# A change to a kernel

A Trainium2 kernel in Tile for eight cores. Each change is traced through the code before it is run; then its result is given, and at the end why.

## The inputs

From the reference program:

~~~python
D_MODEL = 2048
BATCH = 1
SEQ = 256
DEPTH = 2
CHUNK = 64
N_MIXERS = 4
HEAD_DIM = 128
MIX_HEADS = D_MODEL // HEAD_DIM
DIFF_QK_DIM = HEAD_DIM // 2
Q_BLOCK = 128
N_BUCKETS = 32
BUCKET_MAX_DIST = 128
GMLP_WIDTH = D_MODEL
GMLP_BLOCK = 128
GMLP_GROUPS = MIX_HEADS
SWA_WINDOW = 128
SWA_WINDOW_CHUNKS = SWA_WINDOW // CHUNK
SWA_KV_HEADS = MIX_HEADS // 4
SSM_WIDTH = D_MODEL // 2
SSM_GROUP = 16
SSM_GROUPS = SSM_WIDTH // SSM_GROUP
SSM_STATE = 64
MEM_LEN = 256
MEM_HEADS = 4
MEM_WIDTH = MEM_HEADS * HEAD_DIM
FFN_HIDDEN = ((8 * D_MODEL // 3 + 255) // 256) * 256
A_PROJ = 2 * MIX_HEADS * 2 * DIFF_QK_DIM + MIX_HEADS * HEAD_DIM
A_OUT = MIX_HEADS * HEAD_DIM
B_PROJ = 2 * GMLP_WIDTH
B_OUT = GMLP_WIDTH
C_PROJ = (MIX_HEADS + 2 * SWA_KV_HEADS) * HEAD_DIM
C_OUT = MIX_HEADS * HEAD_DIM
D_PROJ = SSM_WIDTH
D_OUT = SSM_WIDTH
EPS = 1e-6
kernel_name = 'hybrid_chunk_causal_trunk'
~~~

## The kernel

This version passes the check below.

~~~python
import numpy as np
import ml_dtypes
from contextlib import ExitStack
from concourse import mybir
import concourse.bass as bass
BF = mybir.dt.bfloat16
F32 = mybir.dt.float32
AF = mybir.ActivationFunctionType
ALU = mybir.AluOpType
AX = mybir.AxisListType
A8 = ("core_a", "core_b", "hbm")
EPS = 1e-6
T = 128
D = 2048
HID = 704
PAYO = 320
PAYX = 272
UNIT = 3072
RING = 11
NB4 = 13
def input_shard_spec():
    return {
        "mem_w_kv": (None, None, A8),
        "norm_ffn_g": (None, A8),
        "ffn_w_gate": (None, None, A8),
        "ffn_w_up": (None, None, A8),
        "ffn_w_down": (None, A8, None),
        "a_w_out": (None, None, A8),
        "b_w_out": (None, None, A8),
        "b_w_s": (None, A8, None, None),
        "b_b_s": (None, A8, None),
        "b_ln_g": (None, A8),
        "b_ln_b": (None, A8),
        "rel_bias": (None, A8),
    }
def _buckets():
    edges = [8, 12, 16, 23, 32, 46, 64, 91]
    res = []
    for rel in range(-255, 129):
        n = abs(rel)
        b = n if n < 8 else 7 + sum(n >= e for e in edges)
        res.append(b + (16 if rel > 0 else 0))
    return res
def kernel(tc, ins, outs):
    with ExitStack() as es:
        _body(tc, tc.nc, ins, outs, es)
def _body(tc, nc, ins, outs, es):
    G = [list(range(8))]
    pid = nc.partition_id()
    bf = ml_dtypes.bfloat16
    PE, ACT, DVE, POOL, SP = nc.tensor, nc.scalar, nc.vector, nc.gpsimd, nc.sync
    cst = np.zeros((128, 256), dtype=np.float32)
    cst[:, 0:128] = np.eye(128)
    cst[:, 128:256] = np.eye(128)[::-1]
    c_bf = nc.inline_tensor(cst.astype(bf), name="cmat")
    oh = np.zeros((32, 384), dtype=np.float32)
    for i, b in enumerate(_buckets()):
        oh[b, i] = 1.0
    c_oh = nc.inline_tensor(oh.astype(bf), name="onehot")
    cp = es.enter_context(tc.sbuf_pool(name="const", bufs=1))
    wp = es.enter_context(tc.sbuf_pool(name="w", bufs=1))
    ap = es.enter_context(tc.sbuf_pool(name="act", bufs=1))
    xp = es.enter_context(tc.sbuf_pool(name="xch", bufs=1))
    big = es.enter_context(tc.sbuf_pool(name="big", bufs=NB4))
    resp = es.enter_context(tc.sbuf_pool(name="res", bufs=6))
    pm = es.enter_context(tc.psum_pool(name="pm", bufs=6))
    pt = es.enter_context(tc.psum_pool(name="pt", bufs=2))
    dp = es.enter_context(tc.tile_pool(name="dram", bufs=1, space=bass.MemoryType.DRAM))
    def mmt(name="mm"):
        return pm.tile([128, 512], F32, name=name, tag="mm")
    def tpt(name="tp"):
        return pt.tile([128, 512], F32, name=name, tag="tp")
    def tptb(name="tpb"):
        return pt.tile([128, 1024], BF, name=name, tag="tp")
    def b4(name, shape=(128, D), dt=BF):
        return big.tile(list(shape), dt, name=name, tag="b4")
    def rtile(name, shape=(128, 2, 128)):
        return resp.tile(list(shape), F32, name=name, tag="res")
    def at(shape, dt, name, **kw):
        return ap.tile(list(shape), dt, name=name, **kw)
    def ct(shape, dt, name):
        return cp.tile(list(shape), dt, name=name)
    o_all = [xp.tile([128, 8, PAYO], BF, name=f"oall{h}") for h in range(2)]
    x_all = [xp.tile([128, 8, PAYX], BF, name=f"xall{h}") for h in range(2)]
    rec = [[xp.tile([128, 8, 128], BF, name=f"rec{h}{j}") for j in range(2)] for h in range(2)]
    st_all = [xp.tile([128, 8, 2], F32, name=f"st{h}") for h in range(2)]
    f_all = [t[:].rearrange("p r f -> p (r f)")[:, 0:2048].rearrange("p (r f) -> p r f", r=8) for t in o_all]
    shared = [t[:] for t in o_all + x_all + st_all + rec[0] + rec[1]]
    cc = es.enter_context(tc.collective(replica_groups=G, shared_outs=shared, sems=28))
    sems = list(cc.sems)
    es.enter_context(tc.manual_schedule())
    def allgather(dst, src):
        s = sems.pop(0)
        inc = cc.remote_dma_broadcast_einops(dst, src, remote_sem=s, repeat="R p f -> S p R f")
        cc.wait_inc(s, inc, acquire=[dst])
    def alltoall(dst, src):
        s = sems.pop(0)
        inc = cc.remote_dma_broadcast_einops(dst[:], src, remote_sem=s, rearrange="R p S f -> S p R f")
        cc.wait_inc(s, inc, acquire=[dst[:]])
    hist = []
    sync_dep = mybir.DependencyInfo(mybir.DependencyClass.Sync, mybir.DependencyReason.DATA)
    flight = {"n": 3}
    def wdma(out, in_, limit=True, gate=None):
        i = SP.dma_start(out=out, in_=in_).ins
        n = flight["n"]
        if limit and len(hist) >= n:
            tc.add_manual_dep(i, hist[-n].name, sync_dep, reason="bound the weight queue")
        if gate is not None:
            tc.add_manual_dep(i, gate.name, sync_dep, reason="let the exchange go first")
        hist.append(i)
    def unit(name):
        return wp.tile([128, UNIT], BF, name=name, tag="ring", bufs=RING)
    def load_in(src, nblk, plan, name, limit):
        v = src[:, 0:nblk * 2048].rearrange("(k p) (s c) -> p k s c", p=128, s=nblk)
        tiles, used, where = {}, {}, {}
        for u, s, a, b in plan:
            if u not in tiles:
                tiles[u], used[u] = unit(name), 0
            t, o = tiles[u], used[u]
            wdma(t[:, o * 256:(o + b - a) * 256].rearrange("p (k c) -> p k c", c=256),
                 v[:, a:b, s, bass.ds(pid * 256, 256)], limit)
            for k in range(a, b):
                where[k, s] = (t, (o + k - a) * 256)
            used[u] += b - a
            yield u, s
        def get(k, s):
            t, o = where[k, s]
            return t[:, o:o + 256]
        yield get
    def load_x(src, nblk, t, limit):
        wdma(t[:], src[:, nblk * 2048:].rearrange("(k p) c -> p k c", p=128)[:, :, bass.ds((pid // 2) * 128, 128)], limit)
    def load_out(src, name, limit=True):
        r = []
        v = src.rearrange("(k p) c -> p k c", p=128)
        for q in range(2):
            t = unit(name)
            tv = t[:, 0:2560].rearrange("p (k c) -> p k c", c=256)
            wdma(tv, v[:, q * 10:q * 10 + 10, :], limit)
            r += [tv[:, k, :] for k in range(10)]
        return r
    def load_gu(l, grp, res):
        h0, h1 = ((0, 384), (384, 704))[grp]
        w = h1 - h0
        g = ins["ffn_w_gate"][l].rearrange("(k p) c -> p k c", p=128)
        u = ins["ffn_w_up"][l].rearrange("(k p) c -> p k c", p=128)
        in_b4 = l == 1 and grp == 1
        k = 0
        while k < 16:
            n = min(3 if in_b4 else 4, 16 - k)
            t = b4(f"gub{l}") if in_b4 else unit(f"gu{l}")
            tv = t[:, 0:n * 2 * w].rearrange("p (k c) -> p k c", c=2 * w)
            wdma(tv[:, :, 0:w], g[:, k:k + n, h0:h1])
            wdma(tv[:, :, w:2 * w], u[:, k:k + n, h0:h1])
            res += [tv[:, q, :] for q in range(n)]
            k += n
            yield
    def load_down(l, gate=None):
        r = []
        s = ins["ffn_w_down"][l]
        for q in range(6):
            t = b4(f"wd{l}_{q}")
            if q == 5:
                POOL.memset(t[64:128, :], 0.0)
                wdma(t[0:64, :], s[640:704, :])
            else:
                wdma(t[:], s[q * 128:(q + 1) * 128, :], True, gate if q == 0 else None)
            r.append(t)
        return r
    xt, mt, wkv = [None, None], [None, None], [None, None]
    hT, hL, memT = [None] * 2, [None] * 2, [None] * 2
    wg, wl = [None] * 2, [None] * 2
    kshape = (128, 16, 128)
    xt[0] = b4("xt0")
    SP.dma_start(out=xt[0][:], in_=ins["x"][0, 0:128, :])
    cmat = ct([128, 256], BF, "cmat_sb")
    ACT.dma_start(out=cmat[:], in_=c_bf[:, :])
    rowsA = ct([64, 128], BF, "rowsA")
    ACT.dma_start(out=rowsA[0:32, :], in_=ins["norm_mix_g"].rearrange("l (o p) -> (l o) p", p=128))
    ACT.dma_start(out=rowsA[32:64, :], in_=ins["norm_mem_g"].rearrange("l (o p) -> (l o) p", p=128))
    ident = cmat[:, 0:128]
    jflip = cmat[:, 128:256]
    R_MEM, R_F, R_Q, R_K, R_SUB, R_MQ, R_MK, R_BS = 32, 0, 4, 5, 6, 7, 9, 11
    rowsB = ct([32, 128], BF, "rowsB")
    DVE.memset(rowsB[:], 0.0)
    lv = ct([1, 4, 64], BF, "lv")
    rb = ct([32, 2], BF, "rb")
    ohs = at([32, 384], BF, "ohs", tag="m1", bufs=5)
    small = []
    def sm(out, in_):
        small.append((out, in_))
    for r, k in ((R_Q, "a_q_norm_g"), (R_K, "a_k_norm_g")):
        sm(rowsB[r:r + 1, :].rearrange("p (a b) -> p a b", a=2), ins[k][0:1, :].unsqueeze(1).to_broadcast([1, 2, 64]))
    sm(rowsB[R_SUB:R_SUB + 1, :], ins["a_subln_g"][0:1, :])
    sm(rowsB[R_MQ:R_MQ + 2, :], ins["mem_q_norm_g"][:, :])
    sm(rowsB[R_MK:R_MK + 2, :], ins["mem_k_norm_g"][:, :])
    sm(rowsB[R_BS:R_BS + 2, :], ins["b_b_s"][0, :, :])
    sm(rowsB[R_F:R_F + 4, :], ins["norm_ffn_g"].rearrange("l (o p) -> (l o) p", p=128))
    sm(rb[:], ins["rel_bias"][:, :])
    sm(ohs[:], c_oh[:, :])
    for i, k in enumerate(("a_lambda_q1", "a_lambda_q2", "a_lambda_k1", "a_lambda_k2")):
        sm(lv[:, i, :], ins[k][0:1, :])
    def smalls(n):
        for _ in range(n):
            if small:
                o, i = small.pop(0)
                POOL.dma_start(out=o, in_=i)
    w0 = []
    for h in range(2):
        mt[h] = b4(f"mt{h}")
    wkv[0] = b4("wkv0", kshape)
    hT[0], hL[0] = b4("hT0", kshape), b4("hL0", kshape)
    memT[0], memT[1] = b4("memT0", kshape), b4("memT1", kshape)
    wg[0], wl[0] = b4("wg0", kshape), b4("wl0", kshape)
    wx0 = b4("wx0", kshape)
    xt[1] = b4("xt1")
    hT[1], hL[1] = b4("hT1", kshape), b4("hL1", kshape)
    wkv[1] = b4("wkv1", kshape)
    wg[1], wl[1] = b4("wg1", kshape), b4("wl1", kshape)
    def load_kv(l):
        wdma(wkv[l][:], ins["mem_w_kv"][l].rearrange("(k p) c -> p k c", p=128), False)
    smalls(14)
    plan0 = [(0, 0, 0, 4), (0, 1, 0, 4), (0, 2, 0, 4), (1, 0, 4, 8), (1, 1, 4, 8), (1, 2, 4, 8),
             (2, 0, 8, 16), (3, 1, 8, 16), (2, 2, 8, 12), (3, 2, 12, 16)]
    for r in load_in(ins["a_w_in"][0], 3, plan0, "win0", False):
        if r == (0, 2):
            SP.dma_start(out=xt[1][:], in_=ins["x"][0, 128:256, :])
        if r == (1, 2):
            SP.dma_start(out=mt[0][:], in_=ins["mem"][0, 0:128, :])
            SP.dma_start(out=mt[1][:], in_=ins["mem"][0, 128:256, :])
            load_kv(0)
        w0 = r
    load_x(ins["a_w_in"][0], 3, wx0, False)
    load_kv(1)
    epst = ct([128, 1], F32, "epst")
    DVE.memset(epst[:], EPS)
    mhalf = ct([128, 2], F32, "mhalf")
    DVE.memset(mhalf[:], -0.5)
    ones_b = ct([128, 128], BF, "ones_b")
    DVE.memset(ones_b[:], 1.0)
    ones_f = ct([128, 128], F32, "ones_f")
    DVE.memset(ones_f[:], 1.0)
    identf = ct([128, 128], F32, "identf")
    actb = [at([128, 6, 128], BF, f"actb{i}") for i in range(2)]
    for t in actb:
        POOL.memset(t[64:128, 5, :], 0.0)
    gvA = ct([128, 64], F32, "gvA")
    gm1 = ct([128, 2], F32, "gm1")
    gv = ct([128, 32], F32, "gv")
    gder = ct([128, 5], F32, "gder")
    def prep_a():
        DVE.tensor_copy(identf[:], ident)
        gp = tptb("gpa")
        PE.transpose(gp[:, 0:64], rowsA[:], ident[0:64, 0:64])
        DVE.tensor_copy(gvA[:], gp[:, 0:64])
    nlam = ct([128, 1], F32, "nlam")
    bias = [ct([128, 256], BF, f"bias{h}") for h in range(2)]
    bdr = dp.tile([2, 384], BF, name="bdr")
    bvec = at([2, 384], BF, "bvec", tag="m1", bufs=5)
    def prep_b():
        gp = tptb("gpb")
        PE.transpose(gp[:, 0:32], rowsB[:], ident[0:32, 0:32])
        bp = tpt("bp")
        PE.matmul(bp[0:2, 0:384], lhsT=rb[:], rhs=ohs[:], start=True, stop=True)
        DVE.tensor_copy(gv[:], gp[:, 0:32])
        ACT.activation(bvec[:], bp[0:2, 0:384], AF.Copy)
        DVE.tensor_copy(gm1[:], gvA[:, bass.ds(pid * 2 + 16, 2)])
        DVE.memset(gder[:], 0.0)
        DVE.tensor_scalar(gder[0:64, 0:1], gv[0:64, R_Q:R_Q + 1], 0.125, None, ALU.mult)
        DVE.tensor_scalar(gder[64:128, 1:2], gv[64:128, R_Q:R_Q + 1], 0.125, None, ALU.mult)
        DVE.tensor_scalar(gder[:, 2:3], gv[:, R_SUB:R_SUB + 1], 0.8, None, ALU.mult)
        DVE.tensor_scalar(gder[:, 3:5], gv[:, R_MQ:R_MQ + 2], 128.0 ** -0.5, None, ALU.mult)
    def prep_l():
        lprod = at([1, 2, 64], F32, "lprod", tag="m1", bufs=5)
        DVE.tensor_tensor(lprod[:], lv[:, 0:2, :], lv[:, 2:4, :], ALU.mult)
        lsum = at([1, 2], F32, "lsum")
        DVE.tensor_reduce(lsum[:], lprod[:], AX.X, ALU.add)
        lexp = at([1, 2], F32, "lexp")
        ACT.activation(lexp[:], lsum[:], AF.Exp)
        nlam1 = at([1, 1], F32, "nlam1")
        DVE.scalar_tensor_tensor(nlam1[:], lexp[:, 1:2], -0.2, lexp[:, 0:1], ALU.add, ALU.subtract)
        return nlam1
    def prep_c(nlam1):
        nlp = tpt("nlp")
        PE.matmul(nlp[:, 0:1], lhsT=ones_f[0:1, :], rhs=nlam1[:], start=True, stop=True)
        DVE.tensor_copy(nlam[:], nlp[:, 0:1])
    def bias_dma():
        SP.dma_start(out=bdr[:], in_=bvec[:])
        for h in range(2):
            src = bdr[h:h + 1, 0:256]
            SP.dma_start(out=bias[h][:], in_=bass.AP(src.tensor, src.offset, [[1, 128], [1, 256]]))
    def bias_mask():
        for h in range(2):
            POOL.memset(bias[h][64:128, 192:256], -1e30)
    def rstd_act(dst, src, scale):
        ACT.activation(dst, src, AF.Ln, scale=scale, bias=epst[:, 0:1])
        ACT.activation(dst, dst, AF.Exp, scale=-0.5)
    kvt, qzt = b4("kvt", (128, 4, 256), F32), b4("qzt", (128, 2, 2, 2, 128), F32)
    kT = [kvt[:, h, :].rearrange("p (a t) -> p a t", a=2) for h in range(2)]
    vv = [kvt[:, 2 + h, :] for h in range(2)]
    qz = [qzt[:, h] for h in range(2)]
    qx = [ct([128, 128], F32, f"qx{h}") for h in range(2)]
    toff = (pid % 2) * 64
    def tok_rstd(src, junk):
        ss = at([128, 1], F32, "ss", bufs=2)
        ACT.activation(junk, src, AF.Square, accum_out=ss[:])
        rs = at([128, 1], F32, "rs0", bufs=4)
        rstd_act(rs[:], ss[:], 1.0 / D)
        return rs
    rsx, rsm = [None, None], [None, None]
    def x_trans(h):
        rsx[h] = tok_rstd(xt[h][:], hL[h][:].rearrange("p k t -> p (k t)"))
        tps = []
        for g in range(2):
            ps = tptb("xtp")
            for k in range(8):
                PE.transpose(ps[:, k * 128:(k + 1) * 128], xt[h][:, (g * 8 + k) * 128:(g * 8 + k + 1) * 128], ident)
            tps.append(ps)
        pieces = []
        for q in range(4):
            g, o = q // 2, (q % 2) * 512
            xg = at([128, 4, 128], F32, "xgt", tag="t2", bufs=4)
            sl_ = slice(q * 4, q * 4 + 4)
            DVE.tensor_tensor(xg[:], tps[g][:, o:o + 512].rearrange("p (k t) -> p k t", t=128),
                              gvA[:, sl_].unsqueeze(2).to_broadcast([128, 4, 128]), ALU.mult)
            ACT.activation(hT[h][:, sl_, :], xg[:], AF.Copy)
            pieces.append((xg, sl_))
        for xg, sl_ in pieces:
            (DVE, POOL)[h].tensor_tensor(hL[h][:, sl_, :], xg[:], hT[h][:, sl_, :], ALU.subtract)
    ps_q, ps_v = [None, None], []
    def in_mm(h, ks):
        if ps_q[h] is None:
            ps_q[h] = mmt("qk")
            ps_v.append(mmt("vx"))
        pv = ps_v[h][:, 0:256]
        for src, lo in ((hT, 0), (hL, 1)):
            for k in ks:
                f, e = k == 0 and lo == 0, k == 15 and lo == 1
                PE.matmul(ps_q[h][:, 0:256], lhsT=src[h][:, k, :], rhs=w0(k, 0), start=f, stop=False)
                PE.matmul(ps_q[h][:, 256:512], lhsT=src[h][:, k, :], rhs=w0(k, 1), start=False, stop=e)
                if lo == 0:
                    PE.matmul(pv, lhsT=src[h][:, k, :], rhs=w0(k, 2), start=f, stop=k == 15)
    def in_mmx(h):
        for src in (hT, hL):
            for k in range(16):
                PE.matmul(ps_v[h][:, 256:384], lhsT=src[h][:, k, :], rhs=wx0[:, k, :],
                          start=src is hT and k == 0, stop=src is hL and k == 15)
    def in_norm(h):
        rs = rsx[h]
        ps1 = ps_q[h]
        sq = at([128, 512], F32, "sqq", tag="ft", bufs=3)
        ss = at([128, 8], F32, "ss9", bufs=2)
        ACT.activation(sq[:], ps1[:], AF.Square, scale=rs[:, 0:1])
        DVE.tensor_reduce(ss[:], sq[:].rearrange("p (g d) -> p g d", d=64), AX.X, ALU.add)
        r8 = at([128, 8], F32, "r9", bufs=2)
        rstd_act(r8[:], ss[:], 1.0 / 64)
        DVE.tensor_scalar(r8[:], r8[:], rs[:, 0:1], None, ALU.mult)
        qn = at([128, 512], F32, "qn", tag="ft", bufs=3)
        DVE.tensor_tensor(qn[:].rearrange("p (g d) -> p g d", d=64),
                          ps1[:].rearrange("p (g d) -> p g d", d=64),
                          r8[:].unsqueeze(2).to_broadcast([128, 8, 64]), ALU.mult)
        ACT.activation(vv[h], ps_v[h][:, 0:256], AF.Copy, scale=rs[:, 0:1])
        return qn
    def in_qt(h, qn):
        tp = tpt("qkt")
        for b in range(4):
            PE.transpose(tp[:, b * 128:(b + 1) * 128], qn[:, b * 128:(b + 1) * 128], identf[:])
        ACT.activation(kvt[:, h, :], tp[:, 256:512], AF.Copy, scale=gv[:, R_K:R_K + 1])
        for i in range(2):
            DVE.tensor_scalar(qz[h][:, :, i, :], tp[:, 0:256].rearrange("p (a t) -> p a t", t=128),
                              gder[:, i:i + 1], None, ALU.mult)
    def inx_norm(h):
        px = ps_v[h][:, 256:384]
        qn = at([128, 128], F32, "qnx", tag="m1", bufs=5)
        ss = at([128, 1], F32, "ssx", bufs=2)
        ACT.activation(qn[:], px, AF.Square, scale=rsx[h][:, 0:1], accum_out=ss[:])
        rstd_act(ss[:], ss[:], 1.0 / 128)
        DVE.tensor_scalar(qn[:], px, rsx[h][:, 0:1], ss[:, 0:1], ALU.mult, ALU.mult)
        return qn
    def qx_t(l, h, qn):
        tx = tpt("qxt")
        PE.transpose(tx[:, 0:128], qn[:], identf[:])
        DVE.tensor_scalar(qx[h][:], tx[:, 0:128], gder[:, 3 + l:4 + l], None, ALU.mult)
    def mem_sq(h):
        rsm[h] = tok_rstd(mt[h][:], (wg, wl)[h][0][:].rearrange("p k t -> p (k t)"))
    def mem_trans(h):
        for g in range(2):
            ps = tptb("mtp")
            for k in range(8):
                PE.transpose(ps[:, k * 128:(k + 1) * 128], mt[h][:, (g * 8 + k) * 128:(g * 8 + k + 1) * 128], ident)
            dst = memT[h][:, g * 8:(g + 1) * 8, :].rearrange("p k t -> p (k t)")
            DVE.tensor_copy(dst, ps[:])
    def mem_w(l, engs, qs=range(4), cpool=False):
        c = R_MEM + 16 * l
        for q in qs:
            sl_ = slice(q * 4, q * 4 + 4)
            wf = at([128, 4, 128], F32, "wf", tag="wf", bufs=2)
            eng = engs[q % 2]
            eng.tensor_tensor(wf[:], wkv[l][:, sl_, :], gvA[:, c + q * 4:c + q * 4 + 4].unsqueeze(2).to_broadcast([128, 4, 128]), ALU.mult)
            if cpool:
                POOL.tensor_copy(wg[l][:, sl_, :], wf[:])
            else:
                ACT.activation(wg[l][:, sl_, :], wf[:], AF.Copy)
            eng.tensor_tensor(wl[l][:, sl_, :], wf[:], wg[l][:, sl_, :], ALU.subtract)
    kv_dst = {0: [[x_all[0][:, :, 0:128], x_all[1][:, :, 0:128]], [x_all[0][:, :, 128:256], x_all[1][:, :, 128:256]]],
              1: [[rec[h][j][:] for j in range(2)] for h in range(2)]}
    ps_kv = [None, None]
    def mem_mm(l):
        ps_kv[l] = mmt("kvp")
        for w in (wg[l], wl[l]):
            for k in range(16):
                for h in range(2):
                    PE.matmul(ps_kv[l][:, h * 128:(h + 1) * 128], lhsT=memT[h][:, k, :], rhs=w[:, k, :],
                              start=w is wg[l] and k == 0 and h == 0, stop=w is wl[l] and k == 15 and h == 1)
    def mem_send(l):
        pf = at([128, 256], F32, "kvf", tag="m1", bufs=5)
        ph = at([128, 256], BF, "kvh")
        pl = at([128, 256], BF, "kvl")
        for h in range(2):
            DVE.tensor_scalar(pf[:, h * 128:(h + 1) * 128], ps_kv[l][:, h * 128:(h + 1) * 128], rsm[h][:, 0:1], None, ALU.mult)
        ACT.activation(ph[:], pf[:], AF.Copy)
        DVE.tensor_tensor(pl[:], pf[:], ph[:], ALU.subtract)
        if l == 0:
            allgather(x_all[0][:, :, 0:256], ph[:])
            allgather(x_all[1][:, :, 0:256], pl[:])
        else:
            for h in range(2):
                allgather(rec[h][0][:], ph[:, h * 128:(h + 1) * 128])
                allgather(rec[h][1][:], pl[:, h * 128:(h + 1) * 128])
    kmT = [ct([128, 256], F32, f"kmT{l}") for l in range(2)]
    vm = [ct([128, 256], F32, f"vm{l}") for l in range(2)]
    def mem_post(l):
        ksl = at([128, 2, 128], F32, "ksl", tag="m1", bufs=5)
        sq = at([128, 256], F32, "sqm", tag="ft", bufs=3)
        ss = at([128, 2], F32, "ssm")
        vml = vm[l][:].rearrange("p (h d) -> p h d", h=2)
        sel = lambda h, j, off: kv_dst[l][h][j][:, bass.ds((pid // 2) + off, 1), :].rearrange("p o d -> p (o d)")
        for h in range(2):
            DVE.tensor_tensor(ksl[:, h, :], sel(h, 0, 0), sel(h, 1, 0), ALU.add)
        DVE.tensor_tensor(sq[:], ksl[:].rearrange("p h d -> p (h d)"), ksl[:].rearrange("p h d -> p (h d)"), ALU.mult)
        DVE.tensor_reduce(ss[:], sq[:].rearrange("p (h d) -> p h d", h=2), AX.X, ALU.add)
        rstd_act(ss[:], ss[:], 1.0 / 128)
        for h in range(2):
            DVE.tensor_tensor(vml[:, h, :], sel(h, 0, 4), sel(h, 1, 4), ALU.add)
        kn = at([128, 2, 128], F32, "kn", tag="m1", bufs=5)
        DVE.tensor_tensor(kn[:], ksl[:], ss[:].unsqueeze(2).to_broadcast([128, 2, 128]), ALU.mult)
        return kn
    def mem_kt(l, kn):
        tp = tpt("kmt")
        for h in range(2):
            PE.transpose(tp[:, h * 128:(h + 1) * 128], kn[:, h, :], identf[:])
        DVE.tensor_scalar(kmT[l][:], tp[:, 0:256], gv[:, R_MK + l:R_MK + l + 1], None, ALU.mult)
    def cross_s(l, h):
        s = mmt("cs")
        PE.matmul(s[:, 0:256], lhsT=qx[h][:], rhs=kmT[l][:], start=True, stop=True)
        nm = at([128, 1], F32, "cnm", bufs=2)
        DVE.tensor_reduce(nm[:], s[:, 0:256], AX.X, ALU.max, negate=True)
        e = at([128, 256], F32, "ce", tag="m1", bufs=5)
        sm_ = at([128, 1], F32, "csm", bufs=2)
        ACT.activation(e[:], s[:, 0:256], AF.Exp, bias=nm[:, 0:1], accum_out=sm_[:])
        DVE.reciprocal(sm_[:], sm_[:])
        DVE.tensor_scalar(e[:], e[:], sm_[:, 0:1], None, ALU.mult)
        return e
    def cross_t(e):
        tp = tpt("cpt")
        for b in range(2):
            PE.transpose(tp[:, b * 128:(b + 1) * 128], e[:, b * 128:(b + 1) * 128], identf[:])
        pT = at([128, 256], F32, "cpT", tag="m1", bufs=5)
        ACT.activation(pT[:], tp[:, 0:256], AF.Copy)
        return pT
    def cross_o(l, pT, pay):
        o = mmt("co")
        for b in range(2):
            PE.matmul(o[:, 0:128], lhsT=vm[l][:, b * 128:(b + 1) * 128], rhs=pT[:, b * 128:(b + 1) * 128], start=(b == 0), stop=(b == 1))
        DVE.tensor_copy(pay[:, 256:320], o[:, bass.ds(toff, 64)])
    def attn_s(h, hd):
        nk = h + 1
        W = nk * 128
        s = mmt("as")
        sv = s[:, 0:2 * W].rearrange("p (i k) -> p i k", i=2)
        PE.matmul(sv, lhsT=jflip, rhs=bias[hd][:, 256 - W:256].unsqueeze(1).to_broadcast([128, 2, W]), start=True, stop=False)
        for i in range(2):
            for b in range(nk):
                PE.matmul(sv[:, i, b * 128:(b + 1) * 128], lhsT=qz[h][:, hd, i, :], rhs=kT[b][:, hd, :],
                          start=False, stop=(i == 1 and b == nk - 1))
        nm = at([128, 2], F32, "anm", bufs=2)
        sm_ = at([128, 2], F32, "asm", bufs=2)
        e = at([128, 2, 256], F32, "ae", tag="t2", bufs=4)
        DVE.tensor_reduce(nm[:], sv, AX.X, ALU.max, negate=True)
        for i in range(2):
            ACT.activation(e[:, i, 0:W], sv[:, i, :], AF.Exp, bias=nm[:, i:i + 1], accum_out=sm_[:, i:i + 1])
        return e, sm_
    def attn_c(h, hd, e, sm_):
        W = (h + 1) * 128
        DVE.reciprocal(sm_[:], sm_[:])
        DVE.tensor_scalar(e[:, 1, 0:W], e[:, 1, 0:W], sm_[:, 1:2], nlam[:, 0:1], ALU.mult, ALU.mult)
        DVE.scalar_tensor_tensor(e[:, 0, 0:W], e[:, 0, 0:W], sm_[:, 0:1], e[:, 1, 0:W], ALU.mult, ALU.add)
    def attn_t(h, hd, e, aT):
        W = (h + 1) * 128
        tp = tpt("atp")
        for b in range(h + 1):
            PE.transpose(tp[:, b * 128:(b + 1) * 128], e[:, 0, b * 128:(b + 1) * 128], identf[:])
        ACT.activation(aT[:, hd, 0:h + 1, :], tp[:, 0:W].rearrange("p (b t) -> p b t", t=128), AF.Copy)
    def attn_o(h, aT):
        o = mmt("ao")
        for hd in range(2):
            for b in range(h + 1):
                PE.matmul(o[:, hd * 128:(hd + 1) * 128], lhsT=vv[b][:, hd * 128:(hd + 1) * 128], rhs=aT[:, hd, b, :],
                          start=(b == 0), stop=(b == h))
        sq = at([128, 256], BF, "aosq")
        ACT.activation(sq[:], o[:, 0:256], AF.Square)
        return o, sq
    def attn_n(h, o, sq, pay):
        PE.matmul(o[:, 256:512], lhsT=ones_b[:], rhs=sq[:], start=True, stop=True)
        r = at([128, 256], F32, "aor", tag="ft", bufs=3)
        rstd_act(r[:], o[:, 256:512], 1.0 / 128)
        DVE.scalar_tensor_tensor(pay[:, 0:256], o[:, 0:256], gder[:, 2:3], r[:], ALU.mult, ALU.mult)
    xres = []
    def own_x():
        for h in range(2):
            ps = tptb("xop")
            for j in range(2):
                PE.transpose(ps[:, j * 128:(j + 1) * 128], xo[:, h, j * 128:(j + 1) * 128], ident)
            t = rtile(f"xres{h}")
            ACT.activation(t[:].rearrange("p j t -> p (j t)"), ps[:, 0:256], AF.Copy)
            xres.append(t)
    x1, x2 = [None, None], [None, None]
    def send_x(xn, g, dst):
        pay = at([128, PAYX], BF, "xpay", bufs=2)
        sq = at([128, 2, 128], BF, "xsq", bufs=2)
        ACT.activation(sq[:], xn[:], AF.Square)
        DVE.tensor_tensor(pay[:, 0:256].rearrange("p (j t) -> p j t", j=2), xn[:],
                          g.unsqueeze(2).to_broadcast([128, 2, 128]), ALU.mult)
        DVE.memset(pay[:, 258:PAYX], 0.0)
        def fin():
            ps = tpt("xst")
            for j in range(2):
                PE.matmul(ps[:, 0:1], lhsT=sq[:, j, :], rhs=ones_b[:, 0:1], start=(j == 0), stop=(j == 1))
            DVE.tensor_copy(pay[:, 256:257], ps[:, 0:1])
            i = DVE.tensor_tensor(pay[:, 257:258], ps[:, 0:1], pay[:, 256:257], ALU.subtract)
            allgather(dst[:], pay[:])
            return i.ins
        return fin
    def recv_rstd(src):
        ss = at([128, 1], F32, "rss", bufs=2)
        DVE.tensor_reduce(ss[:], src[:, :, 256:258], AX.XY, ALU.add)
        rs = at([128, 1], F32, "rrs", bufs=4)
        POOL.tensor_scalar(ss[:], ss[:], 1.0 / D, EPS, ALU.mult, ALU.add)
        POOL.tensor_tensor(rs[:], ss[:], mhalf[:, 0:1], ALU.pow)
        return rs
    def outproj(h, w, res):
        oa = o_all[h]
        x1[h] = rtile("x1")
        ps = mmt("op")
        for j in range(2):
            for k in range(20):
                rhs = oa[:, k // 2, (k % 2) * 128:(k % 2) * 128 + 128] if k < 16 else oa[:, 2 * (k - 16):2 * (k - 16) + 2, 256:320]
                PE.matmul(ps[:, j * 128:j * 128 + 128], lhsT=w[k][:, j * 128:(j + 1) * 128], rhs=rhs, start=(k == 0), stop=(k == 19))
            DVE.tensor_tensor(x1[h][:, j, :], ps[:, j * 128:j * 128 + 128], res[:, j, :], ALU.add)
    rsbt = [None, None]
    def up_rs(h):
        rs = recv_rstd(x_all[h])
        dg = at([128, 128], F32, "dg")
        DVE.tensor_scalar(dg[:], identf[:], rs[:, 0:1], None, ALU.mult)
        return dg
    def up_rb(h, dg):
        rp = tpt("rsbp")
        PE.matmul(rp[:, 0:128], lhsT=ones_f[:], rhs=dg[:], start=True, stop=True)
        rsbt[h] = at([128, 128], F32, "rsb", bufs=2)
        ACT.activation(rsbt[h][:], rp[:, 0:128], AF.Copy)
    def ffn(l, h, wgu, wdn):
        xa = x_all[h]
        act = actb[h]
        dg = up_rs(h)
        rhs = lambda k: xa[:, k // 2, (k % 2) * 128:(k % 2) * 128 + 128]
        rsb4 = lambda n, p0=0, p1=128: rsbt[h][p0:p1, :].unsqueeze(1).to_broadcast([p1 - p0, n, 128])
        pv = lambda ps, n: ps[:, 0:n * 128].rearrange("p (n t) -> p n t", t=128)
        def tiles(w, ps, cols):
            n = len(cols)
            for i in range(16 * n):
                k, q = i // n, i % n
                PE.matmul(ps[:, q * 128:(q + 1) * 128], lhsT=w[k][:, cols[q]:cols[q] + 128], rhs=rhs(k),
                          start=(i == 0), stop=(i == 16 * n - 1))
                if i % 16 == 15:
                    yield
        for grp in range(2):
            pg, pu = mmt("pg"), mmt("pu")
            n = (3, 2)[grp]
            w = wgu[grp]
            yield from tiles(w, pg, [0, 128, 256])
            if grp == 0:
                up_rb(h, dg)
            yield from tiles(w, pu, [384 + q * 128 for q in range(n)])
            sl = at([128, 3, 128], F32, "sl", tag="m1", bufs=5)
            us = at([128, 3, 128], F32, "us", tag="m1", bufs=5)
            gs = at([128, 3, 128], F32, "gs", tag="ft", bufs=3)
            DVE.tensor_tensor(gs[:], pv(pg, 3), rsb4(3), ALU.mult)
            ACT.activation(sl[:], gs[:], AF.Silu)
            if grp == 0:
                DVE.tensor_tensor(us[:], pv(pu, 3), rsb4(3), ALU.mult)
                DVE.tensor_tensor(act[:, 0:3, :], sl[:], us[:], ALU.mult)
            else:
                DVE.tensor_copy(us[0:64, 0, :], gs[64:128, 2, :])
                DVE.tensor_tensor(us[64:128, 0:2, :], pv(pu, 2)[0:64], rsb4(2, 0, 64), ALU.mult)
                DVE.tensor_tensor(us[0:64, 1:3, :], pv(pu, 2)[64:128], rsb4(2, 64, 128), ALU.mult)
                DVE.tensor_tensor(act[:, 3:5, :], sl[:, 0:2, :], us[:, 0:2, :], ALU.mult)
                DVE.tensor_tensor(act[0:64, 5, :], sl[0:64, 2, :], us[0:64, 2, :], ALU.mult)
            yield
        for j in range(2):
            pay = at([128, 8, 128], BF, "dpay", tag="t2", bufs=4)
            for half in range(2):
                ps = mmt("dn")
                if l == 0:
                    for q in range(4):
                        c0 = (half * 4 + q) * 256 + j * 128
                        for k in range(6):
                            PE.matmul(ps[:, q * 128:(q + 1) * 128], lhsT=wdn[k][:, c0:c0 + 128], rhs=act[:, k, :], start=(k == 0), stop=(k == 5))
                else:
                    for k in range(6):
                        wv = wdn[k][:].rearrange("p (s c) -> p s c", s=8)[:, half * 4:half * 4 + 4, j * 128:(j + 1) * 128]
                        PE.matmul(ps[:].rearrange("p (s c) -> p s c", s=4), lhsT=act[:, k, :], rhs=wv, start=(k == 0), stop=(k == 5))
                dst = pay[:, half * 4:half * 4 + 4, :].rearrange("p s t -> p (s t)")
                if half == 0:
                    ACT.activation(dst, ps[:], AF.Copy)
                else:
                    DVE.tensor_copy(dst, ps[:])
                if half == 0:
                    yield
            alltoall(rec[h][j], pay[:])
            yield
    def sum_rec(h, j, res, dst):
        s_ = at([128, 128], F32, "rsum", bufs=2)
        DVE.tensor_reduce(s_[:], rec[h][j][:].rearrange("p r t -> p t r"), AX.X, ALU.add)
        DVE.tensor_tensor(dst, s_[:], res, ALU.add)
    wsT = ct([128, 2, 128], BF, "wsT")
    wsl = ct([128, 2, 128], BF, "wsl")
    lng = ct([128, 256], BF, "lng")
    lnb = ct([128, 256], BF, "lnb")
    def gmlp_load():
        SP.dma_start(out=wsl[:], in_=ins["b_w_s"][0].rearrange("g i j -> i g j"))
        SP.dma_start(out=lng[:], in_=ins["b_ln_g"][0:1, :].to_broadcast([128, 256]))
        SP.dma_start(out=lnb[:], in_=ins["b_ln_b"][0:1, :].to_broadcast([128, 256]))
    def gmlp_prep():
        tp = tptb("wst")
        for g in range(2):
            PE.transpose(tp[:, g * 128:(g + 1) * 128], wsl[:, g, :], ident)
        DVE.tensor_copy(wsT[:].rearrange("p g t -> p (g t)"), tp[:, 0:256])
        DVE.memset(wsT[64:128, :, 0:64], 0.0)
    uu = [ct([128, 256], BF, f"uu{h}") for h in range(2)]
    vg = [ct([128, 256], F32, f"vg{h}") for h in range(2)]
    ps_u = [None, None]
    def in1_mm(h, w, wx, part):
        xa = x_all[h]
        lh = lambda k: xa[:, k // 2, (k % 2) * 128:(k % 2) * 128 + 128]
        if part == 0:
            ps_u[h] = (mmt("vx1"), mmt("uu"))
            ps1, ps2 = ps_u[h]
            for k in range(16):
                PE.matmul(ps1[:, 0:256], lhsT=lh(k), rhs=w(k, 1), start=(k == 0), stop=(k == 15))
        elif part == 1:
            ps1, ps2 = ps_u[h]
            for k in range(16):
                PE.matmul(ps1[:, 256:384], lhsT=lh(k), rhs=wx[:, k, :], start=(k == 0), stop=(k == 15))
        else:
            ps1, ps2 = ps_u[h]
            for k in range(16):
                PE.matmul(ps2[:, 0:256], lhsT=lh(k), rhs=w(k, 0), start=(k == 0), stop=(k == 15))
    def in1_v(h, rs):
        ACT.activation(vg[h][:], ps_u[h][0][:, 0:256], AF.Gelu, scale=rs[:, 0:1])
        bs = at([128, 6], F32, "bns", bufs=2)
        DVE.bn_stats(bs[:], vg[h][:])
        mv = at([128, 2], F32, "mv", bufs=2)
        DVE.bn_aggr(mv[:], bs[:])
        allgather(st_all[h][:], mv[:])
    def in1_u(h, rs):
        ACT.activation(uu[h][:], ps_u[h][1][:, 0:256], AF.Gelu, scale=rs[:, 0:1])
    def in1_q(h, rs):
        px = ps_u[h][0][:, 256:384]
        sq = at([128, 128], F32, "sqx1", tag="m1", bufs=5)
        ss = at([128, 1], F32, "ssx1", bufs=2)
        ACT.activation(sq[:], px, AF.Square, scale=rs[:, 0:1], accum_out=ss[:])
        POOL.tensor_scalar(ss[:], ss[:], 1.0 / 128, EPS, ALU.mult, ALU.add)
        POOL.tensor_tensor(ss[:], ss[:], mhalf[:, 0:1], ALU.pow)
        qn = at([128, 128], F32, "qn1", tag="m1", bufs=5)
        DVE.tensor_scalar(qn[:], px, ss[:, 0:1], rs[:, 0:1], ALU.mult, ALU.mult)
        return qn
    def gmlp_ln(h):
        st = st_all[h]
        mean = st[:, :, 0:1].rearrange("p r o -> p (r o)")
        var = st[:, :, 1:2].rearrange("p r o -> p (r o)")
        mu = at([128, 1], F32, "mu", bufs=2)
        DVE.tensor_reduce(mu[:], mean, AX.X, ALU.add)
        DVE.tensor_scalar(mu[:], mu[:], 0.125, None, ALU.mult)
        dv = at([128, 8], F32, "dv", bufs=2)
        DVE.tensor_scalar(dv[:], mean, mu[:, 0:1], None, ALU.subtract)
        DVE.tensor_tensor(dv[:], dv[:], dv[:], ALU.mult)
        DVE.tensor_tensor(dv[:], dv[:], var, ALU.add)
        vs = at([128, 1], F32, "vs", bufs=2)
        DVE.tensor_reduce(vs[:], dv[:], AX.X, ALU.add)
        POOL.tensor_scalar(vs[:], vs[:], 0.125, EPS, ALU.mult, ALU.add)
        POOL.tensor_tensor(vs[:], vs[:], mhalf[:, 0:1], ALU.pow)
        t1 = at([128, 256], F32, "gt1", tag="ft", bufs=3)
        DVE.scalar_tensor_tensor(t1[:], vg[h][:], mu[:, 0:1], lng[:], ALU.subtract, ALU.mult)
        vn = at([128, 256], BF, "vn")
        DVE.scalar_tensor_tensor(vn[:], t1[:], vs[:, 0:1], lnb[:], ALU.mult, ALU.add)
        return vn
    def gmlp_mm(h, vn):
        ps = mmt("gm")
        for g in range(2):
            PE.matmul(ps[:, g * 128:(g + 1) * 128], lhsT=wsT[:, g, :], rhs=vn[:, g * 128:(g + 1) * 128], start=True, stop=True)
        og = at([128, 256], BF, "og")
        for g in range(2):
            DVE.scalar_tensor_tensor(og[:, g * 128:(g + 1) * 128], ps[:, g * 128:(g + 1) * 128],
                                     gv[:, R_BS + g:R_BS + g + 1], uu[h][:, g * 128:(g + 1) * 128], ALU.add, ALU.mult)
        return og
    def gmlp_t(og, pay):
        tp = tptb("ogt")
        for g in range(2):
            PE.transpose(tp[:, g * 128:(g + 1) * 128], og[:, g * 128:(g + 1) * 128], ident)
        ACT.activation(pay[:, 0:256], tp[:, 0:256], AF.Copy)
    def opay():
        return at([128, PAYO], BF, "opay", bufs=2)
    def act_set(n):
        ACT.preload_act_table_set(n)
    def run(gen, n=99):
        for _ in range(n):
            if next(gen, "end") == "end":
                break
    def x2half(h):
        x2[h] = rtile("x2")
        for j in range(2):
            sum_rec(h, j, x1[h][:, j, :], x2[h][:, j, :])
        return send_x(x2[h], gm1[:, 0:2], x_all[h])
    EXPLN = "natural_log_exp_and_others"
    act_set(EXPLN)
    prep_a()
    x_trans(0)
    in_mm(0, range(0, 4))
    x_trans(1)
    in_mm(0, range(4, 8))
    mem_sq(0)
    mem_trans(0)
    in_mm(1, range(0, 4))
    mem_sq(1)
    mem_trans(1)
    prep_b()
    mem_w(0, (DVE, POOL))
    in_mm(1, range(4, 8))
    mem_mm(0)
    mem_send(0)
    load_kv(1)
    bias_dma()
    bias_mask()
    wout0 = load_out(ins["a_w_out"][0], "wout0", False)
    xo = at([128, 2, 256], BF, "xo", tag="m1", bufs=5)
    SP.dma_start(out=xo[:], in_=ins["x"][0, :, bass.ds(pid * 256, 256)].rearrange("(h t) c -> t h c", h=2))
    gmlp_load()
    wgu0 = [[], []]
    for grp in range(2):
        for _ in load_gu(0, grp, wgu0[grp]):
            pass
    in_mm(0, range(8, 16))
    qn = in_norm(0)
    nl1 = prep_l()
    in_mmx(0)
    qnx = inx_norm(0)
    in_mm(1, range(8, 10))
    prep_c(nl1)
    in_qt(0, qn)
    qx_t(0, 0, qnx)
    in_mm(1, range(10, 11))
    e00 = attn_s(0, 0)
    e01 = attn_s(0, 1)
    mem_w(1, (POOL, POOL), [0, 1, 2], True)
    kn = mem_post(0)
    attn_c(0, 0, *e00)
    attn_c(0, 1, *e01)
    in_mm(1, range(11, 14))
    mem_kt(0, kn)
    aT = at([128, 2, 2, 128], F32, "aT", tag="t2", bufs=4)
    attn_t(0, 0, e00[0], aT)
    attn_t(0, 1, e01[0], aT)
    ce = cross_s(0, 0)
    in_mm(1, range(14, 15))
    o0, sq0 = attn_o(0, aT)
    in_mm(1, range(15, 16))
    pT = cross_t(ce)
    pays = [opay(), opay()]
    attn_n(0, o0, sq0, pays[0])
    cross_o(0, pT, pays[0])
    allgather(o_all[0][:], pays[0][:])
    mem_w(1, (POOL, POOL), [3], True)
    own_x()
    qn = in_norm(1)
    in_mmx(1)
    qnx = inx_norm(1)
    mem_mm(1)
    outproj(0, wout0, xres[0])
    finA = send_x(x1[0], gv[:, R_F:R_F + 2], x_all[0])
    in_qt(1, qn)
    gateA = finA()
    qx_t(0, 1, qnx)
    mem_send(1)
    e10 = attn_s(1, 0)
    e11 = attn_s(1, 1)
    ce = cross_s(0, 1)
    attn_c(1, 0, *e10)
    attn_c(1, 1, *e11)
    kn1 = mem_post(1)
    aT = at([128, 2, 2, 128], F32, "aT", tag="t2", bufs=4)
    flight["n"] = 2
    wdn0 = load_down(0, gateA)
    fA = ffn(0, 0, wgu0, wdn0)
    run(fA, 1)
    attn_t(1, 0, e10[0], aT)
    attn_t(1, 1, e11[0], aT)
    pT = cross_t(ce)
    run(fA, 1)
    o1, sq1 = attn_o(1, aT)
    cross_o(0, pT, pays[1])
    run(fA, 1)
    attn_n(1, o1, sq1, pays[1])
    allgather(o_all[1][:], pays[1][:])
    act_set("silu_and_others")
    run(fA, 1)
    mem_kt(1, kn1)
    gmlp_prep()
    run(fA, 3)
    run(fA, 2)
    outproj(1, wout0, xres[1])
    finB = send_x(x1[1], gv[:, R_F:R_F + 2], x_all[1])
    run(fA, 3)
    finB()
    wx1 = b4("wx1", kshape)
    load_x(ins["b_w_in"][0], 2, wx1, True)
    plan1 = [(0, 1, 0, 8), (0, 1, 8, 12), (1, 1, 12, 16), (1, 0, 0, 8), (2, 0, 8, 16)]
    for r in load_in(ins["b_w_in"][0], 2, plan1, "win1", True):
        w1 = r
    wgu1 = [[], []]
    for _ in load_gu(1, 1, wgu1[1]):
        pass
    gen1 = load_gu(1, 0, wgu1[0])
    run(fA)
    fB = ffn(0, 1, wgu0, wdn0)
    run(fB, 4)
    def mixer1(h, fill, loads):
        fin = x2half(h)
        fill(2)
        fin()
        fill(1)
        loads(0)
        fill(2)
        act_set("gelu_and_others")
        rs = recv_rstd(x_all[h])
        in1_mm(h, w1, wx1, 0)
        in1_v(h, rs)
        in1_mm(h, w1, wx1, 1)
        qn = in1_q(h, rs)
        in1_mm(h, w1, wx1, 2)
        in1_u(h, rs)
        act_set("exp_and_others")
        qx_t(1, h, qn)
        fill(1)
        ce = cross_s(1, h)
        fill(1)
        pT = cross_t(ce)
        act_set("silu_and_others")
        vn = gmlp_ln(h)
        pay = opay()
        fill(1)
        cross_o(1, pT, pay)
        og = gmlp_mm(h, vn)
        fill(1)
        loads(1)
        gmlp_t(og, pay)
        allgather(o_all[h][:], pay[:])
        fill(2)
        outproj(h, late["wout1"], x2[h])
        fin = send_x(x1[h], gv[:, R_F + 2:R_F + 4], x_all[h])
        fill(1)
        fin()
        to_tok(h)
    xtok = [None, None]
    def to_tok(h):
        tp = tpt("xtk")
        for j in range(2):
            PE.transpose(tp[:, j * 128:(j + 1) * 128], x1[h][:, j, :], identf[:])
        xtok[h] = rtile("xtok", (128, 256))
        ACT.activation(xtok[h][:], tp[:, 0:256], AF.Copy)
    late = {}
    def load_late(part):
        if part == 0:
            late["wout1"] = load_out(ins["b_w_out"][0], "wout1")
            flight["n"] = 3
        for _ in range(2):
            next(gen1)
    mixer1(0, lambda n: run(fB, n), load_late)
    run(fB)
    wdn1 = load_down(1)
    fA = ffn(1, 0, wgu1, wdn1)
    run(fA, 4)
    mixer1(1, lambda n: run(fA, n), lambda p: None)
    run(fA)
    def final(h):
        fo = at([128, 256], BF, "fo", bufs=2)
        for j in range(2):
            sum_rec(h, j, xtok[h][:, j * 128:(j + 1) * 128], fo[:, j * 128:(j + 1) * 128])
        allgather(f_all[h], fo[:])
        SP.dma_start(out=outs[0][0, h * 128:(h + 1) * 128, :], in_=f_all[h].rearrange("p r f -> p (r f)"))
    fB = ffn(1, 1, wgu1, wdn1)
    run(fB, 7)
    final(0)
    run(fB)
    final(1)
~~~

## The check

Each version is built for the chip and then run in the instruction-level simulator with its race detector on. The run must end, and the outputs must be finite and agree with the reference within bounds. A version can fail by a data race, a semaphore race, a deadlock, NaN or inf, wrong values, a read of memory that it has not written, or a refusal by the build. The simulator fills memory that was never written with NaN and refuses most reads of bytes that still belong to an earlier tile. Tile gives a tile its slot at its first write; tiles of one tag take their slots in the order in which the code first writes them, while other ready work may be reordered; a deadlock over slots is found when the kernel is built.

## Change 1, to the kernel above

~~~diff
--- before.py
+++ after.py
@@ -216,8 +216,8 @@
     hT[1], hL[1] = b4("hT1", kshape), b4("hL1", kshape)
     wkv[1] = b4("wkv1", kshape)
     wg[1], wl[1] = b4("wg1", kshape), b4("wl1", kshape)
-    def load_kv(l):
-        wdma(wkv[l][:], ins["mem_w_kv"][l].rearrange("(k p) c -> p k c", p=128), False)
+    def load_kv(l, gate=None):
+        wdma(wkv[l][:], ins["mem_w_kv"][l].rearrange("(k p) c -> p k c", p=128), False, gate)
     smalls(14)
     plan0 = [(0, 0, 0, 4), (0, 1, 0, 4), (0, 2, 0, 4), (1, 0, 4, 8), (1, 1, 4, 8), (1, 2, 4, 8),
              (2, 0, 8, 16), (3, 1, 8, 16), (2, 2, 8, 12), (3, 2, 12, 16)]
@@ -418,7 +418,7 @@
         for h in range(2):
             DVE.tensor_scalar(pf[:, h * 128:(h + 1) * 128], ps_kv[l][:, h * 128:(h + 1) * 128], rsm[h][:, 0:1], None, ALU.mult)
         ACT.activation(ph[:], pf[:], AF.Copy)
-        DVE.tensor_tensor(pl[:], pf[:], ph[:], ALU.subtract)
+        i = DVE.tensor_tensor(pl[:], pf[:], ph[:], ALU.subtract)
         if l == 0:
             allgather(x_all[0][:, :, 0:256], ph[:])
             allgather(x_all[1][:, :, 0:256], pl[:])
@@ -426,6 +426,7 @@
             for h in range(2):
                 allgather(rec[h][0][:], ph[:, h * 128:(h + 1) * 128])
                 allgather(rec[h][1][:], pl[:, h * 128:(h + 1) * 128])
+        return i.ins
     kmT = [ct([128, 256], F32, f"kmT{l}") for l in range(2)]
     vm = [ct([128, 256], F32, f"vm{l}") for l in range(2)]
     def mem_post(l):
@@ -435,12 +436,12 @@
         vml = vm[l][:].rearrange("p (h d) -> p h d", h=2)
         sel = lambda h, j, off: kv_dst[l][h][j][:, bass.ds((pid // 2) + off, 1), :].rearrange("p o d -> p (o d)")
         for h in range(2):
-            DVE.tensor_tensor(ksl[:, h, :], sel(h, 0, 0), sel(h, 1, 0), ALU.add)
-        DVE.tensor_tensor(sq[:], ksl[:].rearrange("p h d -> p (h d)"), ksl[:].rearrange("p h d -> p (h d)"), ALU.mult)
+            POOL.tensor_tensor(ksl[:, h, :], sel(h, 0, 0), sel(h, 1, 0), ALU.add)
+        POOL.tensor_tensor(sq[:], ksl[:].rearrange("p h d -> p (h d)"), ksl[:].rearrange("p h d -> p (h d)"), ALU.mult)
         DVE.tensor_reduce(ss[:], sq[:].rearrange("p (h d) -> p h d", h=2), AX.X, ALU.add)
         rstd_act(ss[:], ss[:], 1.0 / 128)
         for h in range(2):
-            DVE.tensor_tensor(vml[:, h, :], sel(h, 0, 4), sel(h, 1, 4), ALU.add)
+            POOL.tensor_tensor(vml[:, h, :], sel(h, 0, 4), sel(h, 1, 4), ALU.add)
         kn = at([128, 2, 128], F32, "kn", tag="m1", bufs=5)
         DVE.tensor_tensor(kn[:], ksl[:], ss[:].unsqueeze(2).to_broadcast([128, 2, 128]), ALU.mult)
         return kn
@@ -457,6 +458,8 @@
         e = at([128, 256], F32, "ce", tag="m1", bufs=5)
         sm_ = at([128, 1], F32, "csm", bufs=2)
         ACT.activation(e[:], s[:, 0:256], AF.Exp, bias=nm[:, 0:1], accum_out=sm_[:])
+        return e, sm_
+    def cross_n(e, sm_):
         DVE.reciprocal(sm_[:], sm_[:])
         DVE.tensor_scalar(e[:], e[:], sm_[:, 0:1], None, ALU.mult)
         return e
@@ -746,8 +749,9 @@
     mem_w(0, (DVE, POOL))
     in_mm(1, range(4, 8))
     mem_mm(0)
-    mem_send(0)
-    load_kv(1)
+    gate0 = mem_send(0)
+    nl1 = prep_l()
+    load_kv(1, gate0)
     bias_dma()
     bias_mask()
     wout0 = load_out(ins["a_w_out"][0], "wout0", False)
@@ -759,73 +763,70 @@
         for _ in load_gu(0, grp, wgu0[grp]):
             pass
     in_mm(0, range(8, 16))
+    prep_c(nl1)
+    in_mmx(0)
     qn = in_norm(0)
-    nl1 = prep_l()
-    in_mmx(0)
     qnx = inx_norm(0)
     in_mm(1, range(8, 10))
-    prep_c(nl1)
     in_qt(0, qn)
     qx_t(0, 0, qnx)
     in_mm(1, range(10, 11))
+    kn = mem_post(0)
     e00 = attn_s(0, 0)
     e01 = attn_s(0, 1)
-    mem_w(1, (POOL, POOL), [0, 1, 2], True)
-    kn = mem_post(0)
+    mem_w(1, (POOL, POOL), [0, 1], True)
+    mem_kt(0, kn)
+    in_mm(1, range(11, 12))
+    ce = cross_s(0, 0)
     attn_c(0, 0, *e00)
     attn_c(0, 1, *e01)
-    in_mm(1, range(11, 14))
-    mem_kt(0, kn)
+    ce = cross_n(*ce)
+    in_mm(1, range(12, 14))
     aT = at([128, 2, 2, 128], F32, "aT", tag="t2", bufs=4)
     attn_t(0, 0, e00[0], aT)
     attn_t(0, 1, e01[0], aT)
-    ce = cross_s(0, 0)
     in_mm(1, range(14, 15))
+    pT = cross_t(ce)
     o0, sq0 = attn_o(0, aT)
     in_mm(1, range(15, 16))
-    pT = cross_t(ce)
     pays = [opay(), opay()]
+    cross_o(0, pT, pays[0])
     attn_n(0, o0, sq0, pays[0])
-    cross_o(0, pT, pays[0])
     allgather(o_all[0][:], pays[0][:])
-    mem_w(1, (POOL, POOL), [3], True)
+    mem_w(1, (POOL, POOL), [2, 3], True)
     own_x()
+    in_mmx(1)
     qn = in_norm(1)
-    in_mmx(1)
     qnx = inx_norm(1)
-    mem_mm(1)
+    in_qt(1, qn)
+    qx_t(0, 1, qnx)
     outproj(0, wout0, xres[0])
-    finA = send_x(x1[0], gv[:, R_F:R_F + 2], x_all[0])
-    in_qt(1, qn)
-    gateA = finA()
-    qx_t(0, 1, qnx)
-    mem_send(1)
+    gateA = send_x(x1[0], gv[:, R_F:R_F + 2], x_all[0])()
     e10 = attn_s(1, 0)
     e11 = attn_s(1, 1)
     ce = cross_s(0, 1)
     attn_c(1, 0, *e10)
     attn_c(1, 1, *e11)
-    kn1 = mem_post(1)
-    aT = at([128, 2, 2, 128], F32, "aT", tag="t2", bufs=4)
+    ce = cross_n(*ce)
     flight["n"] = 2
     wdn0 = load_down(0, gateA)
     fA = ffn(0, 0, wgu0, wdn0)
-    run(fA, 1)
-    attn_t(1, 0, e10[0], aT)
+    run(fA, 4)
+    attn_t(1, 0, e10[0], aT := at([128, 2, 2, 128], F32, "aT", tag="t2", bufs=4))
     attn_t(1, 1, e11[0], aT)
     pT = cross_t(ce)
     run(fA, 1)
     o1, sq1 = attn_o(1, aT)
     cross_o(0, pT, pays[1])
-    run(fA, 1)
+    mem_mm(1)
     attn_n(1, o1, sq1, pays[1])
     allgather(o_all[1][:], pays[1][:])
+    mem_send(1)
+    kn1 = mem_post(1)
     act_set("silu_and_others")
-    run(fA, 1)
+    run(fA, 4)
     mem_kt(1, kn1)
     gmlp_prep()
-    run(fA, 3)
-    run(fA, 2)
     outproj(1, wout0, xres[1])
     finB = send_x(x1[1], gv[:, R_F:R_F + 2], x_all[1])
     run(fA, 3)
@@ -860,7 +861,7 @@
         act_set("exp_and_others")
         qx_t(1, h, qn)
         fill(1)
-        ce = cross_s(1, h)
+        ce = cross_n(*cross_s(1, h))
         fill(1)
         pT = cross_t(ce)
         act_set("silu_and_others")
~~~

### Trace

1. The hunks in order.
 - `load_kv` gains `gate` and hands it to `wdma`, which touches `wkv[l]` (tag b4) and the SP queue.
 - `mem_send` returns the DVE instruction that writes `pl`.
 - `mem_post` moves the `ksl`, `sq` and `vml` operations from DVE to POOL, reading `x_all` or `rec`.
 - `cross_s` returns `(e, sm_)`, and the normalisation becomes `cross_n`.
 - `prep_l` moves to just after `mem_send(0)`, the second `load_kv(1)` takes `gate0`, and `prep_c` moves up.
 - `in_mmx` precedes `in_norm` for both halves (bank of `ps_v[h]`).
 - `mem_post(0)`, `mem_kt`, `cross_s`, `cross_t`, `cross_o` move earlier. `mem_w(1)` is split [0,1] and [2,3].
 - `mem_mm(1)`, `mem_send(1)` and `mem_post(1)` move behind `load_down(0)` and five yields of `fA`.
 - `mixer1` wraps `cross_s` in `cross_n`.

2. Names. `cross_n` is defined beside `cross_s` before any call. All three uses of `cross_s` go through `cross_n` before `cross_t`: (0,0), (0,1) and the one in `mixer1`. `aT := at(...)` as a call argument is legal Python, and the next line reads `aT`. `gate0` and `gateA` are instructions, because `mem_send(0)` and `send_x(...)()` return `i.ins`.

3. The gate on `load_kv(1)`. Can SP wait for a DVE instruction that itself needs a later SP load? `pl` needs `ps_kv[0]`, which needs `memT`, `wg[0]`, `wl[0]`, hence `mt` and `wkv[0]`. All are loaded in the setup, ahead of this DMA. `in_mm(1, range(4, 8))` on PE needs only unit 1, and the later units are also issued in the setup. `prep_l` needs `lv`, loaded by `smalls(14)`. No cycle. `wkv[1]` was already written once in the setup; the second write precedes `mem_w(1)` in code, so its reads are ordered after it.

4. `in_mmx(0)` before `in_norm(0)`. Its first matmul has `start=src is hT and k == 0`, in the bank where columns 0:256 hold `pv`, still to be read by `ACT.activation(vv[h], ps_v[h][:, 0:256], ...)`. Does this destroy the values? The Trainium skill, PSUM page, says `first_mm` clears bits over the 2 KiB bank and not data, and the bytes stay readable. Is any `pv` accumulation still open? `pv` ends at `k == 15` with `lo == 0`. `in_mm(0, range(8, 16))` has run; for half 1, `in_mm(1, range(15, 16))` comes before `in_mmx(1)`. The values survive.

5. PSUM tag mm, six slots. At `attn_s(0, 0)`: `qk` and `vx` of half 0 have been read by `in_norm(0)` and `inx_norm(0)`, and `kvp` by `mem_send(0)`; live are `qk`, `vx` of half 1. Two `as` and one `cs` make five. Later `ao` and `co` with those two make four. Around `mem_mm(1)`: `pg` and `pu` of group 0 are live, then `ao`, `co`, `kvp`, at most five. `attn_n` writes `o[:, 256:512]` in `ao`, which keeps its slot. Tag tp: each tile is evacuated in the function that fills it, so two suffice.

6. Tag b4, 13 slots. Does `load_down(0)` starve `mem_mm(1)`, which now comes later? Live at that point: `memT0`, `memT1`, `wg1`, `wl1`, `kvt` and perhaps `qzt`, six. `hT`, `hL`, `wx0` end at `in_mmx(1)`, and `wkv1` at `mem_w(1, ..., [2, 3])`, all earlier. Seven are free and six are taken by `wd0_*`. `POOL.memset(t[64:128, :], 0.0)` of `wd0_5` therefore waits on nothing later on POOL. `wx1` comes after `mem_mm(1)`. Earlier, `kvt` and `qzt` find the slots of `xt`, `mt`, `wkv0`, `wg0`, `wl0` released. No deadlock here.

7. Tag m1, five slots. `bvec`, `kvf`, `lprod`: three, since `ohs` ended in `prep_b`. With `xo` held until `own_x`: `qnx`; then `ksl`, `kn`; then `ce`, `cpT`; never above four. In half 1: `ce`, `cpT`, then `kvf`, `ksl`, `kn1`. `kn1` lives across `run(fA, 4)`, where `sl` and `us` are written once (yield 7): three. Tag t2, four slots: `e10`, `e11`, `aT`; `dpay` is written only from yield 14. Tag ft, three: `sqm`, `aor`, `gs` are short, and `qn` ends at `in_qt`. `asm` and `csm`, two each, suffice.

8. Yields of `fA`: group 0 gives 3+3+1, group 1 gives 3+2+1, the down part 4. Before: 1+1+1+1+3+2+3 = 12. After: 4+1+4+3 = 12. The first `Silu` is in the seventh segment. `act_set("silu_and_others")` follows five yields and also follows `mem_post(1)`, whose `rstd_act` needs Ln and Exp. The table order is right.

9. POOL operands in `mem_post`. `sel` gives SBUF views of `x_all` or `rec`; `ksl`, `sq`, `vml` are SBUF too. No PSUM operand reaches GpSimd. The inputs are bf16 and the output fp32. Each operation stays inside its own partitions, so the Q7 core warning about partitions written by another core does not bite. The DVE and PE consumers are on other engines and are tracked by tile.

10. `rec` reuse between cores. Half 0 of `ffn(0, 0)` sends `alltoall(rec[h][j], pay[:])` into peers' `rec[0][j]`, which a peer's `mem_post(1)` still reads. Formerly those DVE reads came ahead of the DVE work of `attn_n(1)`, so receipt of the peer's `o_all[1]` proved them done. Now `allgather(o_all[1][:], pays[1][:])` is issued before `mem_send(1)`, so that proof is gone. `finB` comes after the peer's `ksl` reads through `kn`, `mem_kt` and DVE order, but `fA` does not read `x_all[1]`. The `vml` reads on POOL are not in that chain at all.

11. What then orders the remote write after those reads? `rec` is in `shared_outs`, and each call names its local `dst`. Tile's collectives give ready signals for which peers wait, so a peer may write only after the local destination is released. The lines that emit them for this call are left out. If they exist, the alltoall's signal comes after `mem_post(1)` in code and forms no cycle, since the POOL reads wait only for the `mem_send(1)` transfers. For `x_all`, the chain still holds: `cross_o` uses `vm` and, through `pT`, `kmT`, so a peer's `o_all[0]` proves its `mem_post(0)` complete.

12. Semaphores. Counted: 6 for memory, 2 for `o_all`, 2 for `x1`, 4 for `ffn` 0, 8 in `mixer1`, 4 for `ffn` 1, 2 final: 28 against `sems=28`. Each is popped once, in the same order on all cores. `ph` and `pl` are reused by `mem_send(1)` long after the first send, as local tiles tracked by Tile.

13. Weighing. Slots, banks, tables, operands and names close. The riskiest access is the late POOL read of `rec` in `mem_post(1)` against the peers' `alltoall(rec[h][j], pay[:])`. It closes on the collective's tracking of its shared destination, `shared_outs=shared` with the ready signals; without that it would be a data race. The forecast is a pass, with that race as the main alternative.

Verdict before the run: it passes the check (chance of passing: 66 in 100).

### Result

The version failed with a data race.

~~~text
concourse.bass_interp.WorkerRaceCondition: Worker process crashed during simulation: 1 (exit code 1), 2 (exit code 1), 3 (exit code 1), 4 (exit code 1), 5 (exit code 1), 7 (exit code 1), 8 (exit code 1)
Worker 1 raised bass_rust.RaceCondition: Multi-core race on rec00_131: prior op issued by core 5, current op issued by core 5 (detected on core 0)
WRITE(rec00_131) without proper synchronization with prior op WRITE(rec00_131) that updates collective_5_88 to 6, but this WRITE only waited on collective_5_88 >= 0.
Prior Instruction I-1225 :  PL RemoteDMABroadcastHostgenTriggerAnt wait:S[Activation_88]>=72 out=[dt.bfloat16@rec00_131_set:[[1024, 128], [1, 1024]]] in=[dt.bfloat16@kvh_1219_set:[[256, 128], [1, 128]]] contiguous_bytes=256 remote_sem=106 remote_sem_name=collective_5_88 local_sem_update=SyncUpdate(sync_type='semaphore', id=151, ant_name='DMAHOSTGEN2_88', update_mode='sem-add-imm', update_value=16, update_reg=None) src_stride_d=0 src_stride_i=262144 src_stride_j=0 dst_stride_s=256 dst_stride_i=262144 dst_stride_j=0 dim_i=128 dim_j=1 dst_shared=False cce=0 cce_dtype=0 replica_group_size=8 port_p [cut]
Current Instruction I-1508 :  PL RemoteDMABroadcastHostgenTriggerAnt wait:S[Pool_88]>=36 out=[dt.bfloat16@rec00_131_set:[[1024, 128], [1, 1024]]] in=[dt.bfloat16@dpay_1455_set:[[1024, 128], [1, 1024]]] contiguous_bytes=256 remote_sem=111 remote_sem_name=collective_10_88 local_sem_update=SyncUpdate(sync_type='semaphore', id=152, ant_name='DMAHOSTGEN3_88', update_mode='sem-add-imm', update_value=16, update_reg=None) src_stride_d=256 src_stride_i=262144 src_stride_j=0 dst_stride_s=256 dst_stride_i=262144 dst_stride_j=0 dim_i=128 dim_j=1 dst_shared=False cce=0 cce_dtype=0 replica_group_size=8 port [cut]
Prior Instruction Traceback:
File "kernel.py", line 46, in kernel
_body(tc, tc.nc, ins, outs, es)
File "kernel.py", line 824, in _body
mem_send(1)
File "kernel.py", line 427, in mem_send
allgather(rec[h][
~~~

## Trying a fix

Step 10 found it: core 5's allgather I-1225 (collective_5_88, value 6) and alltoall I-1508 (which only waited >= 0) both write core 0's rec00_131. The repair places mem_send(1) and mem_post(1) before attn_n's DVE write of pays[1], and the vml reads before sq, keeping POOL in that chain.

~~~diff
--- before.py
+++ after.py
@@ -438,9 +438,9 @@
         for h in range(2):
             POOL.tensor_tensor(ksl[:, h, :], sel(h, 0, 0), sel(h, 1, 0), ALU.add)
+        for h in range(2):
+            POOL.tensor_tensor(vml[:, h, :], sel(h, 0, 4), sel(h, 1, 4), ALU.add)
         POOL.tensor_tensor(sq[:], ksl[:].rearrange("p h d -> p (h d)"), ksl[:].rearrange("p h d -> p (h d)"), ALU.mult)
         DVE.tensor_reduce(ss[:], sq[:].rearrange("p (h d) -> p h d", h=2), AX.X, ALU.add)
         rstd_act(ss[:], ss[:], 1.0 / 128)
-        for h in range(2):
-            POOL.tensor_tensor(vml[:, h, :], sel(h, 0, 4), sel(h, 1, 4), ALU.add)
         kn = at([128, 2, 128], F32, "kn", tag="m1", bufs=5)
         DVE.tensor_tensor(kn[:], ksl[:], ss[:].unsqueeze(2).to_broadcast([128, 2, 128]), ALU.mult)
@@ -820,8 +820,8 @@
     cross_o(0, pT, pays[1])
     mem_mm(1)
+    mem_send(1)
+    kn1 = mem_post(1)
     attn_n(1, o1, sq1, pays[1])
     allgather(o_all[1][:], pays[1][:])
-    mem_send(1)
-    kn1 = mem_post(1)
     act_set("silu_and_others")
     run(fA, 4)
~~~

Each core now sends o_all[1] after its rec reads: POOL reads, sq, the DVE reduction, kn, then attn_n's payload write. A peer's outproj(1) receives that before its alltoall. Slot counts stay: five mm tiles, m1 and ft unchanged. mem_send(1) needs nothing from o_all[1], so no cycle appears. The main risk is the race detector's view of POOL order for the vml reads, or another race that the first one hid. Chance of passing: 82 in 100.

The patched version passed the check.

The pass confirms that sending `o_all[1]` after `mem_post(1)` supplies the missing order; the patched version was not run on a chip. This cures the fault and keeps the late memory exchange. It gives up the overlap of the `o_all[1]` exchange with `mem_send(1)` and `mem_post(1)`, since `attn_n`'s payload write now follows both on DVE. No run tested the `vml` move alone, so its need is not proven.

## Why change 1 failed

The rule that decides the case is settled for eight cores: `cc.wait_inc` holds only the receiving core's own accesses. In this kernel a sender can learn that its earlier push has landed and been used only from a later exchange out of that receiver, directly or through another core.

In the first kernel `mem_post(1)` preceded `attn_n(1, o1, sq1, pays[1])` on DVE, and `outproj(1, wout0, xres[1])` waited on PE for every core's `o_all[1]`, ahead of the matmuls that produce the alltoall's payload. In the failing version the only exchange sent after `mem_post(1)` and before the alltoall, that of `finB`, fills `x_all[1]`, which `fA` never reads.

On a chip only the checker is seen to object: the message shows a missing order, no damaged bytes, and core 5 does nine `fA` yields and `outproj(1)` between the sends (not run).

The trace in hindsight. Step 11 went wrong. Step 10 had found the lost proof: "Now `allgather(o_all[1][:], pays[1][:])` is issued before `mem_send(1)`, so that proof is gone." Step 11 then closed it on ready signals for `rec`, assumed from `shared_outs=shared`, and step 13 rests its forecast of a pass on the same assumption. The printed helpers contain only a broadcast and a `cc.wait_inc`; the placement of the exchanges was the cross-core order. Step 9 has a harmless slip: `sq` is computed from `ksl`, which is fp32, so not all the inputs moved to POOL are bf16.

Step 10 framed the hazard only as a peer's late read. The reported pair is two writes from one sender, and the same missing exchange exposes both. The patched version restores that exchange for both.

The count in step 12 is right: 28 semaphores. In the changed order the sixth popped is `collective_5` and the eleventh `collective_10`. Counting pops does not show that a buffer may be written again.

To carry over. When a change moves a remote push past another exchange, name for each destination buffer the message that the receiver sends after its last use of the buffer and that the next writer has waited for, directly or through another core; a `wait_inc` on the receiver gives the sender nothing.
